# A change to a kernel

A Trainium2 kernel in raw Bass. Each change is traced through the code before it is run; then its result is given, and at the end why.

## The inputs

From the reference program:

~~~python
D_MODEL = 1024
BATCH = 1
SEQ = 1024
DEPTH = 1
MEM_LEN = 256
EPS = 1e-6
NEG = -1e30
MAX_POS_OFFSET = 4096
MLA_HEADS = 4
MLA_NOPE = 64
MLA_ROPE = 32
MLA_V = 64
MLA_Q_RANK = 192
MLA_KV_RANK = 128
MLA_OUT = MLA_HEADS * MLA_V
ROPE_THETA = 10000.0
LRU_WIDTH = 512
LRU_BLOCKS = 8
LRU_BLOCK = LRU_WIDTH // LRU_BLOCKS
CONV_W = 4
LRU_C = 8.0
DIFF_HEADS = 4
DIFF_DK = 32
DIFF_DV = 2 * DIFF_DK
DIFF_QK = DIFF_HEADS * 2 * DIFF_DK
DIFF_OUT = DIFF_HEADS * DIFF_DV
MIX_WIDTH = MLA_OUT + LRU_WIDTH + DIFF_OUT
IN_SPLITS = (
    MLA_Q_RANK,
    MLA_Q_RANK + MLA_KV_RANK,
    MLA_Q_RANK + MLA_KV_RANK + MLA_ROPE,
    MLA_Q_RANK + MLA_KV_RANK + MLA_ROPE + LRU_WIDTH,
    MLA_Q_RANK + MLA_KV_RANK + MLA_ROPE + 2 * LRU_WIDTH,
    MLA_Q_RANK + MLA_KV_RANK + MLA_ROPE + 2 * LRU_WIDTH + DIFF_QK,
    MLA_Q_RANK + MLA_KV_RANK + MLA_ROPE + 2 * LRU_WIDTH + 2 * DIFF_QK,
)
N_BUCKETS = 32
MAX_DIST = 128
CROSS_HEADS = 4
CROSS_DH = D_MODEL // CROSS_HEADS
~~~

The reference program's inputs, by name, type and shape:

~~~text
x: float32 [1, 1024, 1024]
mem: float32 [1, 256, 1024]
positions: int32 [1, 1024]
rel_bias: float32 [32, 4]
norm_mix: float32 [1, 1024]
w_in: float32 [1, 1024, 2144]
mla_q_norm: float32 [1, 192]
mla_w_uq: float32 [1, 192, 384]
mla_kv_norm: float32 [1, 128]
mla_w_ukv: float32 [1, 128, 512]
lru_conv_w: float32 [1, 4, 512]
lru_conv_b: float32 [1, 512]
lru_w_a: float32 [1, 8, 64, 64]
lru_b_a: float32 [1, 8, 64]
lru_w_x: float32 [1, 8, 64, 64]
lru_b_x: float32 [1, 8, 64]
lru_lambda: float32 [1, 512]
diff_lambda: float32 [1, 4, 32]
diff_norm: float32 [1, 64]
out_norm_mla: float32 [1, 256]
out_norm_lru: float32 [1, 512]
w_out: float32 [1, 1024, 1024]
norm_cross: float32 [1, 1024]
norm_mem: float32 [1, 1024]
w_cq: float32 [1, 1024, 1024]
w_ckv: float32 [1, 1024, 2048]
w_co: float32 [1, 1024, 1024]
norm_ffn: float32 [1, 1024]
peer_w_q: float32 [1, 1024, 1024]
peer_keys: float32 [1, 2, 128, 64]
peer_u: float32 [1, 16384, 1024]
peer_v: float32 [1, 16384, 1024]
norm_final: float32 [1024]
~~~

## The kernel

This version passes the check below. Parts that the changes do not touch are left out, as marked.

~~~python
import math
from contextlib import ExitStack
import concourse.bass as bass
import numpy as np
from concourse import mybir
F32 = mybir.dt.float32
I32 = mybir.dt.int32
U32 = mybir.dt.uint32
ALU = mybir.AluOpType
ACT = mybir.ActivationFunctionType
AX_X = mybir.AxisListType.X
P = 128
D = 1024
KT = D // P
SEQ = 1024
NB = SEQ // P
MEM = 256
MT = MEM // P
EPS = 1e-6
NEG = -1e30
MLA_H, NOPE, ROPE, MLA_V = 4, 64, 32, 64
Q_RANK, KV_RANK = 192, 128
MLA_SCALE = 1.0 / math.sqrt(NOPE + ROPE)
ROPE_THETA = 10000.0
LRU_W, LRU_G, CONV_W = 512, 64, 4
LT = LRU_W // P
DIFF_H, DK, DV = 4, 32, 64
DIFF_SCALE = 1.0 / math.sqrt(DK)
LAM_INIT = 0.8 - 0.6 * math.exp(-0.3 * 0)
CROSS_H = 4
CROSS_SCALE = 1.0 / math.sqrt(D // CROSS_H)
BUCKETS, MAX_DIST = 32, 128
HEADS, NKEYS, TOPK = 8, 128, 16
EXPERTS = HEADS * TOPK
HALF = 512
# ... lines 36 to 42 stand in the diff
BLOCK_SLICES = 2 * (IN_TILES + 4 * KT)
W_SHIFT = (-MEM_SLICES) % W_RING
BAND = 2 * SEQ - P
_COLS = [("mix", KT), ("cross", KT), ("mem", KT), ("ffn", KT), ("qn", 2), ("kvn", 1), ("yn", KT), ("conv_w", CONV_W * LT),
         ("conv_b", LT), ("gate_b", 2 * LT), ("lam", LT), ("freq", 1), ("sign", 1)]
COL, N_COLS = {}, 0
for _name, _n in _COLS:
    COL[_name] = N_COLS
    N_COLS += _n
def bucket_starts():
    exact = BUCKETS // 2
    out = [float(j) for j in range(1, exact + 1)]
    for j in range(1, BUCKETS - exact):
        out.append(float(math.ceil(exact * (MAX_DIST / exact) ** (j / (BUCKETS - exact)))))
    return out
TWO_PI_A = 6.28125
TWO_PI_B = float(np.float32(np.round((2 * math.pi - TWO_PI_A) * 2 ** 21) / 2 ** 21))
TWO_PI_C = 2 * math.pi - TWO_PI_A - TWO_PI_B
ROUND = 1.5 * 2.0 ** 23
PIECES = [("norm_mix", 1.5), ("project_0", 3.9), ("project_1", 5.9), ("project_2", 4.2), ("latents", 0.9),
          ("project_3", 4.2), ("project_4", 2.4), ("mla_up", 1.5), ("conv", 0.8), ("gates", 2.8), ("recur", 2.1),
          ("mla_0", 3.8), ("mla_1", 3.4), ("mla_2", 2.6), ("mla_3", 2.4), ("diff_0", 3.9), ("diff_1", 4.4),
          ("diff_2", 4.5), ("diff_3", 4.4), ("join", 1.4), ("mix_out", 8.9), ("norm_cross", 1.5), ("cross_q", 8.5),
          ("cross_scores", 0.8), ("cross_mix", 1.5), ("cross_out", 8.9), ("norm_ffn", 1.5), ("peer_q", 8.5),
          ("peer_scores", 1.5), ("top_0", 3.9), ("choose_0", 7.5), ("top_1", 5.0), ("choose_1", 9.0)]
FRONT_END = EXPERTS
def on_vector(j):
    return j % SHARE == SHARE - 1
def sum_index(j):
    return j - j // SHARE
def spans():
    total, done, out = sum(n for _, n in PIECES), 0, []
    for name, n in PIECES:
        out.append((name, FRONT_END * done / total, FRONT_END * (done + n) / total))
# ... lines 77 to 86 stand in the diff
FIRST = EXPERTS // 2
# ... lines 88 to 94 stand in the diff
        def pb(name, cols):
            return ctx.enter_context(nc.psum_tensor(name, [P, cols], F32))
# ... lines 97 to 103 stand in the diff
        cols = sb("cols", [P, N_COLS])
        ffn_row = sb("ffn_row", [P, D])
        wuq = sb("wuq", [P, 2, MLA_H * P])
        wukv = sb("wukv", [P, 2, MLA_H * NOPE])
        wgate = sb("wgate", [P, 2, LT, P])
        keys = sb("keys", [P, 2 * NKEYS])
        mem_k = sb("mem_k", [P, KT, MEM])
        mem_v = sb("mem_v", [P, MT, D])
        k_mla = sb("k_mla", [NOPE + ROPE, MLA_H, SEQ])
        v_mla = sb("v_mla", [P, NB, MLA_H * MLA_V])
        k_diff = sb("k_diff", [P, 2, SEQ])
        v_diff = sb("v_diff", [P, NB, DIFF_H * DV])
        x_next = sb("x_next", [P, D])
        x_cur = sb("x_cur", [P, D])
        h_cur = sb("h_cur", [P, D])
        xs = sb("xs", [P, D])
        hT = sb("hT", [P, KT, P])
        e0 = sb("e0", [P, D])
        e1 = sb("e1", [P, D])
        pT = sb("pT", [P, KT, P])
        bias_t = sb("bias_t", [P, 2, SEQ])
        x_in = bias_t[:, 1, :]
        feat_a = sb("feat_a", [P, KT * P])
        feat_b = sb("feat_b", [P, KT * P])
        conv_in = sb("conv_in", [P, LT, P + CONV_W - 1])
        rope_t = sb("rope_t", [NOPE + ROPE, 2, P])
        k_swap = sb("k_swap", [NOPE + ROPE, P])
        h_last = sb("h_last", [P, LT])
        small = sb("small", [P, 128])
        gates_c = sb("gates_c", [P, 2 * LT])
        lru_c = sb("lru_c", [P, 2 * LT])
        lam_t = sb("lam_t", [P, 8])
        pos_i = sb("pos_i", [P, NB], I32)
        pos_q = sb("pos_q", [P, NB])
# ... lines 138 to 145 stand in the diff
        coef = acts
        diag = sb("diag", [P, 4, P])
        out_stat = sb("out_stat", [P, 8])
        latent = feat_a[:, 0:3 * P].rearrange("p (a t) -> p a t", a=3)
        latent_n = feat_a[:, 3 * P:6 * P].rearrange("p (a t) -> p a t", a=3)
        q_diff = feat_a[:, 6 * P:8 * P].rearrange("p (a t) -> p a t", a=2)
        q_mla = feat_b[:, 0:4 * P].rearrange("p (a t) -> p a t", a=4)
        gelu_g = feat_b[:, 4 * P:8 * P].rearrange("p (a t) -> p a t", a=4)
        feat_q = feat_a[:, :].rearrange("p (a t) -> p a t", a=KT)
        cross_oT = feat_b[:, :].rearrange("p (a t) -> p a t", a=KT)
        lru_x = e0[:, 0:512].rearrange("p (a t) -> p a t", a=LT)
        lru_a = e0[:, 512:1024].rearrange("p (a t) -> p a t", a=LT)
        lru_t = e1[:, 0:512].rearrange("p (a t) -> p a t", a=LT)
        lru_i = e1[:, 512:1024].rearrange("p (a t) -> p a t", a=LT)
        table = dots[:, 0:BUCKETS * DIFF_H]
        steps_t = acts[:, 0:(BUCKETS - 1) * DIFF_H]
        top_v = feat_b[:, 0:256].rearrange("p (a k) -> p a k", k=TOPK)
        top_i = feat_b[:, 256:512].bitcast(U32).rearrange("p (a k) -> p a k", k=TOPK)
        top_f = feat_b[:, 512:768].rearrange("p (a k) -> p a k", k=TOPK)
        best_v = feat_b[:, 768:896].rearrange("p (a k) -> p a k", k=TOPK)
        best_i = feat_b[:, 896:1024].bitcast(U32).rearrange("p (a k) -> p a k", k=TOPK)
        pick = pT[:, 0:4, :]
        pick_i = pT[:, 4:6, :].bitcast(U32)
        ids_next, g_next = pT[:, 6, :].bitcast(U32), pT[:, 7, :]
        mem_t = rows[:, 14:16, :].rearrange("p a (k m) -> p (a k) m", m=MEM)
        near = SEQ - 2 * P
        band = [rows[:, 2 * h:2 * h + 2, :].rearrange("p a c -> p (a c)") for h in range(DIFF_H + 1)]
        ahead = rows[:, 13, :]
        gap, dist, hidden = ahead[:, 0:256], ahead[:, 256:512], ahead[:, 512:768]
        ps_sum = pb("ps_sum", D)
        ps_p = [pb("ps_p0", 512), pb("ps_p1", 512)]
        ps_s = pb("ps_s", D)
# ... lines 178 to 180 left out
        cols_in, rows_in, pos_in, mem_in = sem("cols_in"), sem("rows_in"), sem("pos_in"), sem("mem_in")
        consts_in = sem("consts_in")
        w_landed = [sem(f"w_landed{i}") for i in range(W_RING)]
        w_used = sem("w_used")
        consts_made = sem("consts_made")
        ones_made = sem("ones_made")
        ahead_made = sem("ahead_made")
        dve_step, act_step, pool_step = sem("dve_step"), sem("act_step"), sem("pool_step")
        band_step, near_step, any_step, top_step = (sem(n) for n in ("band_step", "near_step", "any_step", "top_step"))
        pre = {n: sem("pre_" + n) for n in
               ("square", "xs", "turned", "memT", "k_out", "v_out", "abs", "exp", "lamsum",
                "lamexp", "rope_arg", "rope_done", "rope_stored", "band", "stored", "flag", "steps", "gaps", "near")}
        x_landed, rope_landed = sem("x_landed"), sem("rope_landed")
        bias_landed, bias_used = [sem("bias_landed0"), sem("bias_landed1")], sem("bias_used")
        handed = sem("handed")
        squared, scaled, turned, hT_made = sem("squared"), sem("scaled"), sem("turned"), sem("hT_made")
        proj_out = [sem(f"proj_out{g}") for g in range(5)]
        lat_sq, lat_sum, lat_n = sem("lat_sq"), sem("lat_sum"), sem("lat_n")
        up_q, up_k, up_v, q_swap, q_nope, q_rope, k_rope, kv_out = (sem(n) for n in (
            "up_q", "up_k", "up_v", "q_swap", "q_nope", "q_rope", "k_rope", "kv_out"))
        conv_done, gate_ps, gate_out, decay_out, root_in, root_out = (sem(n) for n in (
            "conv_done", "gate_ps", "gate_out", "decay_out", "root_in", "root_out"))
        lru_sq, lru_sum, lru_done = sem("lru_sq"), sem("lru_sum"), sem("lru_done")
        s_ps, s_max, s_exp, w_done = sem("s_ps"), sem("s_max"), sem("s_exp"), sem("w_done")
        p_turned, pT_made, pv_ps = sem("p_turned"), sem("pT_made"), sem("pv_ps")
        y_made, y_turned, yT_made = sem("y_made"), sem("y_turned"), sem("yT_made")
        out_added = sem("out_added")
        q_out = sem("q_out")
        c_ps, c_max, c_exp, c_norm, c_turned, c_pT, co_ps, co_out = (sem(n) for n in (
            "c_ps", "c_max", "c_exp", "c_norm", "c_turned", "c_pT", "co_ps", "co_out"))
# ... lines 211 to 219 stand in the diff
        fin_sum, fin_sq, fin_made, fin_stored = sem("fin_sum"), sem("fin_sq"), sem("fin_made"), sem("fin_stored")
        class Steps:
            def __init__(self, semaphore):
                self.sem, self.origin, self.n = semaphore, 0, 0
            def start(self, origin):
                self.origin, self.n = origin, 0
            def note(self, ins):
                ins.then_inc(self.sem, 1)
                self.n += 1
            def settle(self, eng):
                eng.wait_ge(self.sem, self.origin + self.n)
            def run(self, eng, ins):
                self.note(ins)
                self.settle(eng)
        def ge(eng, semaphore, value):
            if isinstance(value, int) and value <= 0:
                return
            eng.wait_ge(semaphore, value)
# ... lines 238 to 243 left out
        class Pace:
            def __init__(self, position):
                self.position, self.at, self.bp = position, 0, None
                self.first = self.last = 0
            def start(self, bp):
                self.at, self.bp = 0, bp
            def to(self, r):
                if self.bp is not None:
                    for p in range(self.at, r):
                        self.position(self.bp, p)
# ... lines 254 to 262 left out
        def counter(eng, name):
            reg = eng.alloc_register(name)
            eng.reg_mov(reg, 0)
            return reg
        wide = [NB]
        def key_tiles(b):
            return 2 if isinstance(b, int) else wide[0]
        def wait_more(eng, semaphore, waited, n):
            eng.wait_ge(semaphore, eng.snap(waited) + n)
            eng.reg_add(waited, waited, n)
        block = ctx.enter_context(nc.Block())
        @block.sync
        def _(sp):
            def load_w(i, n):
                slot = (i + W_SHIFT) % W_RING if isinstance(n, int) and n < MEM_SLICES else (i - MEM_SLICES) % W_RING
                ge(sp, w_used, n - W_RING + 1)
# ... lines 279 to 284 left out
            sp.dma_start(rows[:, 11, :].bitcast(I32), positions.partition_broadcast(P)).then_inc(pos_in, 16)
            sp.dma_start(pos_i[:, :], pos_cols).then_inc(pos_in, 16)
            sp.dma_start(table[:, :], rel_bias.partition_broadcast(P)).then_inc(rows_in, 16)
            sp.dma_start(g_cur[:, 0:4 * DK], diff_lambda.partition_broadcast(P)).then_inc(rows_in, 16)
# ... lines 289 to 303 left out
            def store_mask():
# ... lines 305 to 311 left out
                with sp.Else():
                    for reg, value in ((row_at, 0), (col_at, 0), (row_step, P), (col_step, 0)):
                        sp.reg_mov(reg, value)
                    with sp.Fori(0, NB) as b:
                        for h in range(DIFF_H + 1):
                            sp.wait_ge(ones_made, 1)
                            sp.wait_ge(pre["band"], b * (DIFF_H + 1) + (h + 1))
                            sp.dma_start(bias_d[h, bass.ds(b * P, P), 0:SEQ], rows[:, h, :]).then_inc(pre["stored"], 16)
                    sp.wait_ge(pre["stored"], 16 * NB * (DIFF_H + 1))
                sp.nop()
            def store_band(h, n):
                sp.dma_start(bias_d[h, 0:P, :], rows[:, 2 * h:2 * h + 2, :].rearrange("p a c -> p (a c)")[:, 0:BAND])\
                  .then_inc(pre["stored"], 16)
                sp.wait_ge(pre["stored"], 16 * n)
            def store_biases():
# ... lines 327 to 331 left out
                with sp.Else():
                    sp.nop()
                sp.nop()
# ... lines 335 to 337 left out
            def load_bias(b, h):
                turn = (h + 1) % (DIFF_H + 1)
                at, left = sp.snap(row_at, min_val=0, max_val=SEQ - P), sp.snap(col_at, min_val=0, max_val=SEQ - P)
# ... lines 341 to 343 left out
                else:
                    ge(sp, bias_used, b * (DIFF_H + 1) + max(turn - 1, 0))
                sp.dma_start(bias_t[:, turn % 2, :], bias_d[h, bass.ds(at, P), bass.ds(left, SEQ)]).then_inc(bias_landed[turn % 2], 16)
# ... lines 347 to 349 left out
            def load_x(b):
# ... lines 351 to 353 left out
                ge(sp, bias_used, b * (DIFF_H + 1) - 1)
                sp.dma_start(x_in[:, :], x[bass.ds(b * P, P), :]).then_inc(x_landed, 16)
            def load_rope(b):
                sp.wait_ge(ones_made, 1)
                ge(sp, q_rope, b)
                ge(sp, k_rope, b)
                sp.dma_start(rope_t[NOPE:NOPE + ROPE, :, :],
                             rope_d[:, :, bass.ds(b * P, P)].rearrange("c r t -> r c t")).then_inc(rope_landed, 16)
# ... lines 362 to 391 left out
            def load_gain(b):
                sp.wait_ge(ones_made, 1)
                sp.wait_ge(ids_handed, 2 * b + 2)
                sp.dma_start(e1[:, :], final_gain.partition_broadcast(P)).then_inc(gain_landed, 16)
            pace = Pace(None)
            pace.run(front, 0)
            with sp.Fori(1, NB) as b:
                pace.run(front, b)
                load_gain(b)
            sp.wait_ge(fin_stored, 16 * NB)
        @block.gpsimd
        def _(pool):
            pool.memset(ident[:, :], 0.0).then_inc(pool_step, 1)
            pool.iota(iota_i[:, :], [[1, TOPK]], base=0, channel_multiplier=0).then_inc(consts_made, 1)
            pool.iota(rows[:, 13, :].bitcast(I32), [[1, SEQ]], base=0, channel_multiplier=-1).then_inc(consts_made, 1)
            pool.wait_ge(pool_step, 1)
            pool.affine_select(out=ident[:, :], in_=ident[:, :], compare_op=ALU.not_equal, fill=1.0, base=0,
# ... lines 409 to 442 stand in the diff
                wait()
                for j, start in enumerate(bucket_starts()):
                    for m, h in zip(mask, heads):
                        add(pool.tensor_scalar(m, dist, start, steps_t[:, j * DIFF_H + h:j * DIFF_H + h + 1], ALU.is_ge, ALU.mult))
                    wait()
                    for m, d in zip(mask, dst):
                        add(pool.tensor_tensor(d, d, m, ALU.add))
                    wait()
            pool.wait_ge(consts_made, 3)
            pool.tensor_copy(ahead, ahead.bitcast(I32)).then_inc(ahead_made, 1)
            pool.wait_ge(ahead_made, 1)
            pool.wait_ge(pre["steps"], 1)
            pool.wait_ge(pre["flag"], 1)
            jumps = pool.alloc_register("jumps_pool")
            pool.reg_load(jumps, flag[0:1, 0:1])
            with pool.If_eq(jumps, 0):
                band_steps = Steps(band_step)
                mask = [rows[:, 10, h * 256:(h + 1) * 256] for h in range(DIFF_H)]
# ... lines 461 to 468 left out
                pool.nop().then_inc(pre["gaps"], 1)
# ... lines 470 to 478 left out
            with pool.Else():
                dist_any, hidden_any = rows[:, 5, :], rows[:, 11, :]
                mask = [rows[:, 6 + h, :] for h in range(DIFF_H)]
                tiles = [rows[:, h, :] for h in range(DIFF_H + 1)]
                first_ahead, own = lam_t[:, 6:7], lam_t[:, 7:8]
                any_waited, noted = counter(pool, "any_waited"), [0]
# ... lines 485 to 490 left out
                stored_waited = counter(pool, "stored_waited")
# ... lines 492 to 494 left out
                with pool.Fori(0, NB) as b:
                    add(pool.tensor_copy(own, pos_q[:, bass.ds(b, 1)]))
                    wait()
                    add(pool.tensor_scalar(dist_any, rows[:, 12, :], own, -1.0, ALU.subtract, ALU.mult))
                    wait()
                    add(pool.tensor_scalar(dist_any, dist_any, 0.0, None, ALU.max))
                    add(pool.memset(tiles[DIFF_H], 0.0))
                    wait()
                    bias_of(add, wait, dist_any, mask, tiles[0:DIFF_H], range(DIFF_H))
                    add(pool.tensor_scalar(hidden_any, ahead, first_ahead, NEG, ALU.is_gt, ALU.mult))
                    wait()
                    add(pool.tensor_scalar(first_ahead, first_ahead, float(P), None, ALU.add))
                    wait()
                    for h in range(DIFF_H + 1):
                        pool.tensor_tensor(tiles[h], tiles[h], hidden_any, ALU.add).then_inc(pre["band"], 1)
                    wait_more(pool, pre["stored"], stored_waited, 16 * (DIFF_H + 1))
# ... lines 511 to 524 stand in the diff
        def _(pe):
            def mem_slice(i):
                slot = (i + W_SHIFT) % W_RING
                before = sum(1 for j in range(i) if (j + W_SHIFT) % W_RING == slot)
                pe.wait_ge(w_landed[slot], 16 * (before + 1))
                return w_ring[:, slot, :]
            uses0 = [sum(1 for j in range(MEM_SLICES) if (j + W_SHIFT) % W_RING == s) for s in range(W_RING)]
            def block_slice(b, i):
                slot = i % W_RING
                pe.wait_ge(w_landed[slot], 16 * (BLOCK_SLICES // W_RING) * b + 16 * (uses0[slot] + i // W_RING + 1))
                return w_ring[:, slot, :]
            pe.wait_ge(consts_made, 3)
            for t in range(MT):
                pe.wait_ge(pre["xs"], t + 1)
                for g in range(2):
                    if t:
                        pe.wait_ge(pre["memT"], 2 * (t - 1) + g + 1)
# ... lines 542 to 545 left out
            for f in range(KT):
                if f >= 4 and f % 2 == 0:
                    pe.wait_ge(pre["k_out"], f // 2 - 1)
                for half in range(2):
                    w = mem_slice(2 * f + half).rearrange("p (k c) -> p k c", k=4)
                    for k in range(4):
                        kt = 4 * half + k
# ... lines 553 to 571 left out
            def col_tile(b, i, dst):
                for half in range(2):
                    w = block_slice(b, 2 * i + half).rearrange("p (k c) -> p k c", k=4)
                    for k in range(4):
                        kt = 4 * half + k
                        ins = pe.matmul(dst, w[:, k, :], hT[:, kt, :], start=(kt == 0), stop=(kt == KT - 1))
                    ins.then_inc(w_used, 1)
            def project(b, g, first, n):
# ... lines 580 to 583 left out
                for i in range(n):
# ... lines 585 to 588 left out
                    else:
                        for half in range(2):
                            w = block_slice(b, 2 * (first + i) + half).rearrange("p (k c) -> p k c", k=4)
                            for k in range(4):
                                kt = 4 * half + k
# ... lines 594 to 638 left out
            def scores(b, n):
                ge(pe, s_max, 12 * b + n)
                for c0, c1 in key_spans(b):
                    if n < MLA_H:
                        ins = pe.matmul(ps_s[:, c0:c1], q_mla[0:NOPE + ROPE, n, :], k_mla[:, n, c0:c1], start=True, stop=True)
                    else:
                        half = n - MLA_H
                        r = DK * (half % 4)
                        ins = pe.matmul(ps_s[:, c0:c1], q_diff[r:r + DK, half // 4, :], k_diff[r:r + DK, half // 4, c0:c1],
# ... lines 648 to 735 left out
                        ins = pe.matmul(ps_s[:, h * 2 * NKEYS:(h + 1) * 2 * NKEYS], feat_q[:, 4 * g + h, :], keys[:, :],
                                        start=True, stop=True)
                    ins.then_inc(k_ps, 1)
            front = {
                "norm_mix": lambda b: turn_x(b, 0), "latents": latents, "mla_up": mla_up, "gates": gates, "recur": recur,
                "join": join, "mix_out": mix_out, "norm_cross": lambda b: turn_x(b, 1),
                "cross_q": lambda b: queries(b, 0, 25), "cross_scores": cross_scores, "cross_mix": cross_mix,
                "cross_out": cross_out, "norm_ffn": lambda b: turn_x(b, 2), "peer_q": lambda b: queries(b, 1, 41),
                "peer_scores": peer_scores,
            }
            for g, (first, n) in enumerate([(0, 3), (3, 4), (7, 4), (11, 4), (15, 2)]):
                front[f"project_{g}"] = lambda b, g=g, first=first, n=n: project(b, g, first, n)
            for h in range(4):
                front[f"mla_{h}"] = lambda b, h=h: mla(b, h)
                front[f"diff_{h}"] = lambda b, h=h: diff(b, h)
            def add_row(bp, p):
                j = p - SUM_LAG
# ... lines 753 to 759 stand in the diff
                        ins = pe.matmul(ps_sum[:, c * 512:(c + 1) * 512], diag[:, n % 4, :], v_rows[:, j % G_RING, c * 512:(c + 1) * 512],
                                        start=(n == 0), stop=(n == SUM_ROWS - 1), skip_group_check=True)
                    ins.then_inc(v_used, 1)
            pace = Pace(add_row)
            pe.nop().then_inc(v_used, SUM_SLOTS)
            pe.wait_ge(consts_in, 80)
            pe.wait_ge(ones_made, 1)
            pace.run(front, 0)
            for first, last, wide[0] in LOOPS:
                with pe.Fori(first, last) as b:
                    pace.start(b - 1)
                    pace.run(front, b)
                    pace.to(END)
            pace.start(NB - 1)
            pace.to(END)
        @block.scalar
        def _(act):
            def copy(dst, src, scale=1.0):
                return act.activation(dst, src, ACT.Copy, scale=scale)
            def square_x(b, n):
                if n == 0:
                    act.wait_ge(x_landed, 16 * b + 16)
                    ge(act, handed, b)
# ... lines 783 to 799 left out
            for c in range(2):
# ... lines 801 to 804 left out
                if c == 0:
                    act.nop().then_inc(pre["rope_done"], 1)
# ... lines 807 to 820 left out
            def project_1(b):
# ... lines 822 to 824 left out
                copy(k_diff[:, :, bass.ds(b * P, P)], ps_p[1][:, 2 * P:4 * P].rearrange("p (a t) -> p a t", a=2)).then_inc(proj_out[1], 1)
# ... lines 826 to 833 left out
            def project_4(b):
                pace.part(1)
                act.wait_ge(w_used, products(b, 34))
                copy(v_diff[:, bass.ds(b, 1), :].rearrange("p a c -> p (a c)"), ps_p[0][:, 0:2 * P]).then_inc(proj_out[4], 1)
            def mla_up(b):
# ... lines 839 to 842 left out
                copy(k_mla[0:NOPE, :, bass.ds(b * P, P)], ps_p[0][0:NOPE, :].rearrange("p (a t) -> p a t", a=MLA_H)).then_inc(kv_out, 1)
                act.wait_ge(up_v, b + 1)
                copy(v_mla[:, bass.ds(b, 1), :].rearrange("p a c -> p (a c)"), ps_t[1][:, 0:MLA_H * MLA_V]).then_inc(kv_out, 1)
# ... lines 846 to 906 left out
                for g in range(2):
                    act.wait_ge(k_ps, 2 * b + g + 1)
                    copy((e0, e1)[g][:, :], ps_s[:, :]).then_inc(k_out, 1)
            def choose(b):
                pace.part(0.5)
                act.wait_ge(g_arg, b + 1)
                act.activation(g_next[:, :], g_next[:, :], ACT.Exp).then_inc(g_exp, 1)
            front = {
                "norm_mix": lambda b: None if isinstance(b, int) else square_x(b, 0), "project_0": project_0, "project_1": project_1, "project_2": project_2,
                "project_3": project_3, "project_4": project_4, "mla_up": mla_up, "gates": gates,
                "norm_cross": lambda b: square_x(b, 1), "cross_q": lambda b: queries(b, 0), "cross_scores": cross_scores,
                "cross_mix": cross_mix, "norm_ffn": lambda b: square_x(b, 2), "peer_q": lambda b: queries(b, 1),
                "peer_scores": peer_scores, "choose_1": choose,
            }
            for h in range(4):
                front[f"mla_{h}"] = lambda b, h=h: mla(b, h)
                front[f"diff_{h}"] = lambda b, h=h: diff(b, h)
# ... lines 924 to 930 stand in the diff
                    n = sum_index(j)
                    if j % STEP == 0:
                        act.wait_ge(coef_made, bp * STEPS + (j // STEP + 1))
                    act.wait_ge(v_used, bp * SUM_ROWS + (n + SUM_SLOTS - 3))
                    act.activation(diag[:, n % 4, :], ident[:, :], ACT.Copy, scale=coef[:, j:j + 1]).then_inc(diag_made, 1)
            def finish(bp):
                act.wait_ge(fin_sum, bp + 1)
                act.activation(e0[:, :], x_cur[:, :], ACT.Square, accum_out=out_stat[:, 0:1]).then_inc(fin_sq, 1)
                act.wait_ge(ones_made, 1)
                act.wait_ge(fin_made, bp + 1)
                act.dma_start(out[bass.ds(bp * P, P), :], x_cur[:, :]).then_inc(fin_stored, 16)
            pace = Pace(position)
            pace.run(front, 0)
            for first, last, wide[0] in LOOPS:
                with act.Fori(first, last) as b:
                    pace.start(b - 1)
                    pace.run(front, b)
                    pace.to(END)
                    finish(b - 1)
            pace.start(NB - 1)
            pace.to(END)
            finish(NB - 1)
        @block.vector
        def _(dve):
            steps = Steps(dve_step)
            scores_waited, keys_waited, top_waited = (counter(dve, n) for n in ("scores_waited", "keys_waited", "top_waited"))
# ... lines 957 to 967 left out
            for t in range(MT):
                dve.wait_ge(pre["square"], t + 1)
                run(dve.tensor_scalar(small[:, 2:3], small[:, t:t + 1], 1.0 / D, EPS, ALU.mult, ALU.add))
# ... lines 971 to 988 left out
            pos_k = rows[:, 11, :]
            run(dve.tensor_copy(pos_q[:, :], pos_i[:, :]))
            run(dve.tensor_copy(rows[:, 12, :], pos_k.bitcast(I32)))
            pos_k = rows[:, 12, :]
            run(dve.tensor_tensor(rows[:, 11, 0:SEQ - 1], pos_k[:, 1:], pos_k[:, 0:SEQ - 1], ALU.subtract))
            run(dve.tensor_scalar(rows[:, 11, 0:SEQ - 1], rows[:, 11, 0:SEQ - 1], 1.0, None, ALU.not_equal))
            run(dve.tensor_reduce(small[:, 5:6], rows[:, 11, 0:SEQ - 1], AX_X, ALU.max))
            run(dve.tensor_copy(flag[:, :], small[:, 5:6]))
            dve.nop().then_inc(pre["flag"], 1)
            r = slice(NOPE, NOPE + ROPE)
            angle, turns = rows[r, 11, :], e0[r, :]
            run(dve.tensor_scalar(angle, pos_k[r, :], cols[r, COL["freq"]:COL["freq"] + 1], None, ALU.mult))
            for c, t in enumerate((x_cur[r, :], h_cur[r, :])):
# ... lines 1002 to 1009 left out
                pi = float(np.nextafter(np.float32(math.pi), np.float32(0)))
                run(dve.tensor_scalar(t, t, pi, -pi, ALU.min, ALU.max))
                dve.nop().then_inc(pre["rope_arg"], 1)
# ... lines 1013 to 1033 left out
            def near_biases(heads):
# ... lines 1035 to 1049 left out
                with dve.Else():
                    dve.nop()
                dve.nop()
            def scale_x(b, n):
                pace.part(0.3)
                dve.wait_ge(squared, 3 * b + n + 1)
                run(dve.tensor_scalar(small[:, 4:5], small[:, n:n + 1], 1.0 / D, EPS, ALU.mult, ALU.add))
# ... lines 1057 to 1086 left out
            def mla_up(b):
# ... lines 1088 to 1091 left out
                dve.tensor_tensor(k_mla[rr, :, bass.ds(b * P, P)], bc(pT[rr, 3:4, :], [ROPE, MLA_H, P]),
# ... lines 1093 to 1147 left out
            def mla(b, h):
# ... lines 1149 to 1154 left out
                if h == MLA_H - 2:
                    dve.nop().then_inc(bias_used, 1)
            def diff(b, h):
# ... lines 1158 to 1165 left out
                dve.nop().then_inc(bias_used, 1)
# ... lines 1167 to 1237 left out
            def choose(b, g):
# ... lines 1239 to 1257 left out
                run(dve.tensor_copy(pick[:, 0:2, c4], pick_i[:, :, c4]))
                for c in range(2):
                    pace.part(0.5 + 0.25 * c)
                    place = pick[:, c, c4].rearrange("p (h k) -> p h k", h=4)
                    found = pick[:, 2 + c, c4].rearrange("p (h k) -> p h k", h=4)
                    run(dve.tensor_tensor(pairs, bc(place.unsqueeze(3), wide_shape),
                                          bc(iota_f[:, :].unsqueeze(1).unsqueeze(1), wide_shape), ALU.is_equal))
                    pace.part(0.58 + 0.25 * c)
                    run(dve.tensor_tensor(pairs, pairs, bc(tf[:, hs, c, :].unsqueeze(2), wide_shape), ALU.mult))
                    pace.part(0.66 + 0.25 * c)
                    run(dve.tensor_reduce(found, pairs, AX_X, ALU.add))
                run(dve.scalar_tensor_tensor(ids_next[:, c4], pick[:, 2, c4], float(NKEYS), pick[:, 3, c4], ALU.mult, ALU.add))
                if g == 0:
                    hand_first_ids(b)
                    return
                dve.wait_ge(g_exp, b + 1)
                run(dve.tensor_reduce(small[:, 106:106 + HEADS], g3, AX_X, ALU.add))
# ... lines 1275 to 1297 stand in the diff
                "recur": recur, "join": join, "mix_out": lambda b: add_out(b, 34), "norm_cross": lambda b: norm(b, 1, "cross"),
                "cross_scores": cross_scores, "cross_mix": cross_mix, "cross_out": lambda b: add_out(b, 66),
                "norm_ffn": lambda b: norm(b, 2, "ffn"), "top_0": lambda b: top(b, 0), "top_1": lambda b: top(b, 1),
                "choose_0": lambda b: choose(b, 0), "choose_1": lambda b: choose(b, 1),
            }
            for h in range(4):
# ... lines 1304 to 1310 stand in the diff
                if EARLY <= p < EXPERTS:
                    multiply_row(bp, p)
                if EXPERTS <= p < EXPERTS + EARLY and not isinstance(bp, int):
# ... lines 1314 to 1320 stand in the diff
                       .then_inc(v_added, 1)
                done = p - GATE_LAG
                if done >= STEP and done % STEP == 0 and done <= EXPERTS:
                    s = done // STEP - 1
                    dve.wait_ge(acts_made, bp * STEPS + s + 1)
                    a = slice(s * STEP, (s + 1) * STEP)
                    dve.tensor_tensor(coef[:, a], g_cur[:, a], acts[:, a], ALU.mult).then_inc(coef_made, 1)
            def finish(bp):
                dve.wait_ge(v_used, bp * SUM_ROWS + (SUM_ROWS + SUM_SLOTS))
                dve.wait_ge(v_added, bp * (EXPERTS // SHARE) + (EXPERTS + G_RING) // SHARE)
                dve.tensor_tensor(x_cur[:, :], x_cur[:, :], ps_sum[:, :], ALU.add).then_inc(fin_sum, 1)
                dve.wait_ge(fin_sq, bp + 1)
                run(dve.tensor_scalar(out_stat[:, 1:2], out_stat[:, 0:1], 1.0 / D, EPS, ALU.mult, ALU.add))
                rsqrt(out_stat[:, 2:3], out_stat[:, 1:2], out_stat[:, 3:4])
                dve.wait_ge(gain_landed, 16 * bp + (0 if isinstance(bp, int) else 16))
                dve.scalar_tensor_tensor(x_cur[:, :], x_cur[:, :], out_stat[:, 2:3], e1[:, :], ALU.mult, ALU.mult)\
# ... lines 1337 to 1343 stand in the diff
            scale_x(0, 0)
            scale_steps += steps.n
            near_biases(range(VECTOR_HEADS - 1))
            prologue_steps = steps.n - scale_steps
            pace.run(front, 0)
            hand_ids(0)
            for p in range(EARLY):
                multiply_row(0, p)
            hand_over(0)
            first_steps = steps.n - prologue_steps
            finish_steps = 12
            for first, last, wide[0] in LOOPS:
                with dve.Fori(first, last) as b:
                    steps.start(b * (first_steps + finish_steps) + (prologue_steps - finish_steps))
                    pace.start(b - 1)
                    pace.run(front, b)
                    hand_ids(b)
# ... lines 1361 to 1364 left out
            pace.start(NB - 1)
            steps.start(prologue_steps + NB * first_steps + (NB - 1) * finish_steps)
            pace.to(END)
            finish(NB - 1)
def kernel(x, mem, positions, rel_bias, norm_mix, w_in, mla_q_norm, mla_w_uq, mla_kv_norm, mla_w_ukv, lru_conv_w, lru_conv_b,
           lru_w_a, lru_b_a, lru_w_x, lru_b_x, lru_lambda, diff_lambda, diff_norm, out_norm_mla, out_norm_lru, w_out,
           norm_cross, norm_mem, w_cq, w_ckv, w_co, norm_ffn, peer_w_q, peer_keys, peer_u, peer_v, norm_final):
    import concourse.bacc as bacc
    from concourse.bass_utils import run_bass_kernel_spmd
    A = np.asarray
    def column_slices(w):
        n = w.shape[1] // P
        return w.reshape(2, 4, P, n, P).transpose(3, 0, 2, 1, 4).reshape(2 * n, P, HALF)
    def row_slices(w):
        return w.reshape(KT, P, 2, HALF).transpose(2, 0, 1, 3).reshape(2 * KT, P, HALF)
    def swapped(w):
        return np.concatenate([w[..., ROPE // 2:], w[..., :ROPE // 2]], axis=-1)
    w = A(w_in)[0]
    at = np.cumsum([0, Q_RANK, KV_RANK, ROPE, LRU_W, LRU_W, 256, 256, 256])
    c_q, c_kv, k_r, x_l, g_l, q_d, k_d, v_d = (w[:, at[i]:at[i + 1]] for i in range(8))
    w_in_own = np.concatenate([c_q, k_r, swapped(k_r), c_kv, q_d, k_d, x_l, g_l, v_d], axis=1)
    ckv = A(w_ckv)[0]
    wstream = np.concatenate([column_slices(ckv[:, :D]), row_slices(ckv[:, D:]), column_slices(w_in_own), row_slices(A(w_out)[0]),
                              column_slices(A(w_cq)[0]), row_slices(A(w_co)[0]), column_slices(A(peer_w_q)[0])])
    columns = np.zeros((P, N_COLS), np.float32)
    def put(name, a, rows=P):
        a = A(a).reshape(-1, rows).T
        columns[0:rows, COL[name]:COL[name] + a.shape[1]] = a
# ... lines 1393 to 1395 left out
    columns[:, COL["qn"]] = A(mla_q_norm)[0, 0:P]
    columns[0:Q_RANK - P, COL["qn"] + 1] = A(mla_q_norm)[0, P:]
    dn = A(diff_norm)[0]
    put("yn", np.concatenate([A(out_norm_mla)[0], A(out_norm_lru)[0], dn, dn, dn, dn]))
    put("gate_b", np.concatenate([A(lru_b_a).reshape(-1), A(lru_b_x).reshape(-1)]))
    freq = np.float32(ROPE_THETA) ** (-np.arange(0, ROPE, 2, dtype=np.float32) / np.float32(ROPE))
    columns[NOPE:NOPE + ROPE, COL["freq"]] = np.concatenate([freq, freq])
    columns[NOPE:NOPE + ROPE, COL["sign"]] = np.repeat(np.float32([-1, 1]), ROPE // 2)
    uq = A(mla_w_uq)[0].reshape(Q_RANK, MLA_H, NOPE + ROPE)
    uq = np.concatenate([uq, swapped(uq[:, :, NOPE:])], axis=2).reshape(Q_RANK, MLA_H * P)
    w_uq = np.zeros((P, 2, MLA_H * P), np.float32)
    w_uq[:, 0] = uq[0:P]
    w_uq[0:Q_RANK - P, 1] = uq[P:]
    ukv = A(mla_w_ukv)[0].reshape(KV_RANK, MLA_H, 2, NOPE)
    w_ukv = ukv.transpose(0, 2, 1, 3).reshape(KV_RANK, 2, MLA_H * NOPE)
    w_gates = np.zeros((P, 2, LT, P), np.float32)
    for a, g in enumerate((A(lru_w_a)[0], A(lru_w_x)[0])):
        for i in range(LRU_W // LRU_G):
            r = (i % 2) * LRU_G
            w_gates[r:r + LRU_G, a, i // 2, r:r + LRU_G] = g[i]
    pk = A(peer_keys)[0]
    keys_t = np.zeros((P, 2 * NKEYS), np.float32)
    keys_t[0:64, 0:NKEYS] = pk[0].T
    keys_t[64:128, NKEYS:] = pk[1].T
    ins = {
# ... lines 1421 to 1428 stand in the diff
    aps = {k: nc.dram_tensor("in_" + k, v.shape, mybir.dt.from_np(v.dtype), kind="ExternalInput").ap() for k, v in ins.items()}
    out = nc.dram_tensor("out", (SEQ, D), F32, kind="ExternalOutput").ap()
    program(nc, *aps.values(), out)
    r = run_bass_kernel_spmd(nc, [{"in_" + k: v for k, v in ins.items()}], core_ids=[0])
    return r.results[0]["out"].reshape(1, SEQ, D)
~~~

## The check

Each version is built for the chip and then run in the instruction-level simulator with its race detector on. The run must end, and the outputs must be finite and agree with the reference within bounds. A version can fail by a data race, a semaphore race, a deadlock, NaN or inf, wrong values, a read of memory that it has not written, or a refusal by the build. The simulator fills memory that was never written with NaN and refuses most reads of bytes that still belong to an earlier tile. The race detector takes semaphore waits and drains, with what follows from them, as order. Queue order serves between TensorE's matmuls and transposes, except in the row-tile case below; on another engine it does not order a compute instruction's write after an earlier compute instruction's read, whatever the distance. It also counts as data races, when nothing orders them, two engines on one PSUM bank and 32-partition quadrant, reads included; two matmuls from different row tiles of one tiling mode into one bank and quadrant; and two Pool instructions in which different Q7 cores both read or both write the same 16 partitions, the cores being counted from each operand's start partition. A wait on an engine's compute instruction covers its earlier compute instructions. Most reads of SBUF or PSUM bytes last written under another tensor's name are refused, padding included.

## Change 1, to the kernel above

~~~diff
--- before.py
+++ after.py
@@ -36,7 +36,7 @@
 VECTOR_HEADS = 3
 W_RING = 7
 G_RING = 8
-STEP = 8
+STEP = 2
 STEPS = EXPERTS // STEP
 IN_TILES = 17
 MEM_SLICES = 4 * KT
@@ -77,10 +77,9 @@
         done += n
     return out
 LOOPS = [(1, 4, 4), (4, 6, 6), (6, NB, NB)]
-GATE_LAG = 1
-DIAG_LAG = STEP + 2
-SUM_LAG = STEP + 3
-GATHER_LAG = STEP + 4
+GATE_LAG = 0
+DIAG_LAG = STEP
+SUM_LAG = STEP + 1
 SHARE = 8
 SUM_ROWS = EXPERTS - EXPERTS // SHARE
 SUM_SLOTS = G_RING - G_RING // SHARE
@@ -88,7 +87,7 @@
 EARLY = G_RING
 END = EXPERTS + SUM_LAG
 def program(nc, x, wstream, columns, w_uq, w_ukv, w_gates, keys_t, ffn_gain, final_gain, mem, positions, pos_cols,
-            rel_bias, diff_lambda, peer_u, peer_v, out):
+            rel_bias, diff_lambda, peer_uv, out):
     with ExitStack() as ctx:
         def sb(name, shape, dt=F32):
             return ctx.enter_context(nc.sbuf_tensor(name, shape, dt))
@@ -97,7 +96,8 @@
         def sem(name):
             return ctx.enter_context(nc.semaphore(name))
         rows = sb("rows", [P, 2 * G_RING, D])
-        u_rows, v_rows = rows[:, 0:G_RING, :], rows[:, G_RING:2 * G_RING, :]
+        uv_rows = rows[:, :, :].rearrange("p (s c) d -> p s (c d)", c=2)
+        u_rows, v_rows = uv_rows[:, :, 0:D], uv_rows[:, :, D:2 * D]
         w_ring = sb("w_ring", [P, W_RING, HALF])
         ident = sb("ident", [P, P])
         ones = sb("ones", [P, P])
@@ -138,8 +138,7 @@
         flag = sb("flag", [P, 1], I32)
         iota_i = sb("iota_i", [P, TOPK], I32)
         iota_f = sb("iota_f", [P, TOPK])
-        ids_u = sb("ids_u", [P, EXPERTS], U32)
-        ids_v = sb("ids_v", [P, EXPERTS], U32)
+        ids = sb("ids", [P, EXPERTS], U32)
         g_cur = sb("g_cur", [P, EXPERTS])
         dots = sb("dots", [P, EXPERTS])
         acts = sb("acts", [P, EXPERTS])
@@ -211,9 +210,8 @@
         k_ps, k_out = sem("key_ps"), sem("key_out")
         g_arg, g_exp = sem("g_arg"), sem("g_exp")
         x_copied, gain_landed = sem("x_copied"), sem("gain_landed")
-        x_handed, ids_handed, v_ids_handed = sem("x_handed"), sem("ids_handed"), sem("v_ids_handed")
-        u_landed = [sem(f"u_landed{i}") for i in range(G_RING)]
-        v_landed = [sem(f"v_landed{i}") for i in range(G_RING)]
+        x_handed, ids_handed = sem("x_handed"), sem("ids_handed")
+        landed = [sem(f"landed{i}") for i in range(G_RING)]
         u_used, v_used = sem("u_used"), sem("v_used")
         v_added = sem("v_added")
         acts_made, coef_made, diag_made = sem("acts_made"), sem("coef_made"), sem("diag_made")
@@ -409,34 +407,19 @@
                                pattern=[[-1, P]], channel_multiplier=1).then_inc(consts_made, 1)
             for t in (k_mla, v_mla, k_diff, v_diff, conv_in, h_last):
                 pool.memset(t[tuple(slice(None) for _ in t.shape)], 0.0).then_inc(consts_made, 1)
-            u_waited, v_waited, v_added_waited, ids_waited, v_ids_waited = (counter(pool, n) for n in (
-                "u_waited", "v_waited", "v_added_waited", "ids_waited", "v_ids_waited"))
-            def gather_u(j):
-                wait_more(pool, u_used, u_waited, 1)
-                pool.indirect_dma_start(u_rows[:, j % G_RING, :], None, peer_u,
-                                        bass.IndirectOffsetOnAxis(ap=ids_u[:, j:j + 1], axis=0)).then_inc(u_landed[j % G_RING], 16)
-            def gather_v(j):
+            v_waited, v_added_waited, ids_waited = (counter(pool, n) for n in ("v_waited", "v_added_waited", "ids_waited"))
+            def gather(j):
                 if on_vector(j):
                     wait_more(pool, v_added, v_added_waited, 1)
                 else:
                     wait_more(pool, v_used, v_waited, 1)
-                pool.indirect_dma_start(v_rows[:, j % G_RING, :], None, peer_v,
-                                        bass.IndirectOffsetOnAxis(ap=ids_v[:, j:j + 1], axis=0)).then_inc(v_landed[j % G_RING], 16)
-            def retrieve(more):
-                wait_more(pool, ids_handed, ids_waited, 1)
-                for i in range(G_RING, EXPERTS):
-                    gather_u(i)
-                    if i == GATHER_LAG:
-                        wait_more(pool, v_ids_handed, v_ids_waited, 1)
-                    if i >= GATHER_LAG:
-                        gather_v(i - GATHER_LAG)
-                for j in range(EXPERTS - GATHER_LAG, EXPERTS):
-                    k = j - (EXPERTS - GATHER_LAG)
-                    if more and k == 0:
-                        wait_more(pool, ids_handed, ids_waited, 1)
-                    if more and k < G_RING:
-                        gather_u(k)
-                    gather_v(j)
+                pool.indirect_dma_start(uv_rows[:, j % G_RING, :], None, peer_uv,
+                                        bass.IndirectOffsetOnAxis(ap=ids[:, j:j + 1], axis=0)).then_inc(landed[j % G_RING], 16)
+            def retrieve(b):
+                for half in range(2):
+                    wait_more(pool, ids_handed, ids_waited, 1)
+                    for j in range(half * FIRST, (half + 1) * FIRST):
+                        gather(j)
             def bias_of(add, wait, dist, mask, dst, heads):
                 for d, h in zip(dst, heads):
                     add(pool.tensor_scalar(d, dist, 0.0, table[:, h:h + 1], ALU.mult, ALU.add))
@@ -511,14 +494,9 @@
             pool.nop()
             pool.wait_ge(pre["rope_done"], 2)
             pool.wait_ge(pre["v_out"], 4)
-            wait_more(pool, ids_handed, ids_waited, 1)
-            for k in range(G_RING):
-                gather_u(k)
-            with pool.Fori(0, NB - 1):
-                retrieve(True)
-            retrieve(False)
-            u_last, v_last, v_added_last = pool.snap(u_waited), pool.snap(v_waited), pool.snap(v_added_waited)
-            pool.wait_ge(u_used, u_last)
+            with pool.Fori(0, NB) as b:
+                retrieve(b)
+            v_last, v_added_last = pool.snap(v_waited), pool.snap(v_added_waited)
             pool.wait_ge(v_used, v_last)
             pool.wait_ge(v_added, v_added_last)
         @block.tensor
@@ -753,7 +731,7 @@
                 if j >= 0 and not on_vector(j):
                     n = sum_index(j)
                     pe.wait_ge(diag_made, bp * SUM_ROWS + n + 1)
-                    pe.wait_ge(v_landed[j % G_RING], bp * (16 * EXPERTS // G_RING) + 16 * (j // G_RING + 1))
+                    pe.wait_ge(landed[j % G_RING], bp * (16 * EXPERTS // G_RING) + 16 * (j // G_RING + 1))
                     if j == 0:
                         ge(pe, fin_sum, bp)
                     for c in range(2):
@@ -924,7 +902,7 @@
             def position(bp, p):
                 if p % STEP == STEP - 1 and p < EXPERTS:
                     s = p // STEP
-                    act.wait_ge(u_used, bp * EXPERTS + (G_RING + (s + 1) * STEP))
+                    act.wait_ge(u_used, bp * EXPERTS + (s + 1) * STEP)
                     act.activation(acts[:, s * STEP:(s + 1) * STEP], dots[:, s * STEP:(s + 1) * STEP], ACT.Gelu).then_inc(acts_made, 1)
                 j = p - DIAG_LAG
                 if 0 <= j < EXPERTS and not on_vector(j):
@@ -1275,23 +1253,20 @@
                 run(dve.reciprocal(small[:, 114:114 + HEADS], small[:, 106:106 + HEADS]))
                 run(dve.tensor_tensor(g3, g3, bc(small[:, 114:114 + HEADS].unsqueeze(2), [P, HEADS, TOPK]), ALU.mult))
             def hand_first_ids(b):
-                dve.tensor_copy(ids_u[:, 0:FIRST], ids_next[:, 0:FIRST]).then_inc(ids_handed, 1)
+                dve.tensor_copy(ids[:, 0:FIRST], ids_next[:, 0:FIRST]).then_inc(ids_handed, 1)
             def hand_ids(b):
                 if isinstance(b, int):
                     dve.wait_ge(pre["rope_stored"], 32)
-                dve.wait_ge(u_used, b * EXPERTS + G_RING)
-                dve.tensor_copy(ids_u[:, FIRST:], ids_next[:, FIRST:]).then_inc(ids_handed, 1)
+                ge(dve, u_used, b * EXPERTS)
+                dve.tensor_copy(ids[:, FIRST:], ids_next[:, FIRST:]).then_inc(ids_handed, 1)
                 dve.tensor_tensor(h_cur[:, :], xs[:, :], ffn_row[:, :], ALU.mult).then_inc(handed, 1)
                 dve.wait_ge(handed, b + 1)
             def hand_over(b):
-                dve.wait_ge(v_used, b * SUM_ROWS + SUM_SLOTS)
-                dve.tensor_copy(ids_v[:, :], ids_next[:, :]).then_inc(v_ids_handed, 1)
                 ge(dve, coef_made, b * STEPS)
                 steps.note(dve.tensor_copy(g_cur[:, :], g_next[:, :]))
                 ge(dve, fin_stored, 16 * b)
                 dve.tensor_copy(x_cur[:, :], x_next[:, :]).then_inc(x_handed, 1)
                 dve.wait_ge(x_handed, b + 1)
-                dve.wait_ge(v_ids_handed, b + 1)
                 steps.settle(dve)
             front = {
                 "norm_mix": lambda b: norm(b, 0, "mix"), "latents": latents, "mla_up": mla_up, "conv": conv, "gates": gates,
@@ -1304,7 +1279,7 @@
                 front[f"mla_{h}"] = lambda b, h=h: mla(b, h)
                 front[f"diff_{h}"] = lambda b, h=h: diff(b, h)
             def multiply_row(bp, p):
-                dve.wait_ge(u_landed[p % G_RING], bp * (16 * EXPERTS // G_RING) + 16 * (p // G_RING + 1))
+                dve.wait_ge(landed[p % G_RING], bp * (16 * EXPERTS // G_RING) + 16 * (p // G_RING + 1))
                 row = u_rows[:, p % G_RING, :]
                 dve.tensor_tensor_reduce(row, row, h_cur[:, :], 1.0, 0.0, ALU.mult, ALU.add, dots[:, p:p + 1]).then_inc(u_used, 1)
             def position(bp, p):
@@ -1314,7 +1289,6 @@
                     multiply_row(bp + 1, p - EXPERTS)
                 j = p - SUM_LAG
                 if j >= 0 and on_vector(j):
-                    dve.wait_ge(v_landed[j % G_RING], bp * (16 * EXPERTS // G_RING) + 16 * (j // G_RING + 1))
                     dve.wait_ge(v_added, bp * (EXPERTS // SHARE) + (j + G_RING) // SHARE)
                     dve.wait_ge(coef_made, bp * STEPS + (j // STEP + 1))
                     dve.scalar_tensor_tensor(x_cur[:, :], v_rows[:, j % G_RING, :], coef[:, j:j + 1], x_cur[:, :], ALU.mult, ALU.add)\
@@ -1337,7 +1311,6 @@
                    .then_inc(fin_made, 1)
             dve.wait_ge(consts_in, 80)
             dve.wait_ge(consts_made, 9)
-            dve.nop().then_inc(u_used, G_RING)
             dve.nop().then_inc(v_added, G_RING // SHARE)
             pace = Pace(position)
             scale_steps = -steps.n
@@ -1421,8 +1394,8 @@
         "x": A(x)[0], "wstream": wstream, "columns": columns, "w_uq": w_uq, "w_ukv": w_ukv, "w_gates": w_gates, "keys_t": keys_t,
         "ffn_gain": A(norm_ffn)[0], "final_gain": A(norm_final), "mem": A(mem)[0], "positions": A(positions)[0],
         "pos_cols": A(positions)[0].reshape(NB, P).T,
-        "rel_bias": A(rel_bias).reshape(-1), "diff_lambda": A(diff_lambda)[0].reshape(-1), "peer_u": A(peer_u)[0],
-        "peer_v": A(peer_v)[0],
+        "rel_bias": A(rel_bias).reshape(-1), "diff_lambda": A(diff_lambda)[0].reshape(-1),
+        "peer_uv": np.concatenate([A(peer_u)[0], A(peer_v)[0]], axis=1),
     }
     ins = {k: np.ascontiguousarray(v) for k, v in ins.items()}
     nc = bacc.Bacc("TRN2", target_bir_lowering=False, num_devices=1)
~~~

### Trace

1. The hunks, in order.
- `STEP` goes 8 to 2, so `STEPS` goes 16 to 64.
- `GATE_LAG` 1 to 0, `DIAG_LAG` 10 to 2, `SUM_LAG` 11 to 3; `GATHER_LAG` is removed. `END = EXPERTS + SUM_LAG` is a context line and goes 139 to 131. `EARLY = G_RING` stays 8.
- `peer_u` and `peer_v` become `peer_uv`, 2048 columns wide.
- `rows` is viewed as eight slots of 2048 floats; u is the first half and v the second.
- `ids_u`, `ids_v` become `ids`; `u_landed`, `v_landed` become `landed`; `v_ids_handed` is gone.
- Pool: one `gather(j)` per row, in two halves of 64, with no `u_used` wait.
- PE waits on `landed`.
- ACT waits `u_used >= bp*128 + (s+1)*STEP` without the 8 seed.
- DVE: ids copies go to `ids`; `hand_over` loses the `v_used` and `v_ids_handed` waits; `multiply_row` waits on `landed`; the vector sum loses its landed wait; the nop adding 8 to `u_used` is removed.
- Host: `peer_uv` is a concatenation along axis 1.

2. Shapes. `rows` is [128, 16, 1024]; `"p (s c) d -> p s (c d)"` with c=2 gives [128, 8, 2048], contiguous. Slot s covers old rows 2s and 2s+1. The gather destination has 2048 elements per partition and the source row has 2048, so they agree. `ids[:, j:j+1]` is uint32 like the old tables. Space shrinks by one [P,128] tile.

3. Does the ring refill too early without the `u_used` wait? Seeds are `v_used` 7 and `v_added` 1. Gather 8 is the eighth non-vector gather, waiting `v_used >= 8`, which is row 0 summed by PE. That matmul needs `diag_made`, which needs `coef_made`, which needs `acts_made`, which needs `u_used` for row 0. The DVE in-place write on `u_rows[:, 0]` is therefore ordered ahead. Gather 15 waits `v_added >= 2`, the DVE sum of row 7, later on the same engine than multiply 7, and a wait on an engine's compute instruction covers its earlier compute instructions. The refill is ordered.

4. Does the vector sum read v before it lands? Its own landed wait is gone, but in block 0 DVE already executed `dve.wait_ge(landed[p % G_RING], ...)` for row j in `multiply_row`, and u and v arrive in one DMA. That closes it there. PE's wait on `landed[j % 8]` for row j cannot be met by another fill, because the next fill of that slot comes after this row's `v_used`.

5. Overwrite of `ids`. `hand_first_ids(b)` runs in `choose_0`, which by the piece weights ends near position 114; rows 0..63 of the previous block were awaited through `landed` by position 63. `hand_ids(b)` awaits `u_used >= 128*b`, which for b=1 is 8 prologue rows plus rows 8..127 = 128. Block 0 and the first trip satisfy this.

6. Early use of `rows`. Slots 4..7 (old rows 8..15) can now be filled from `choose_0` of block 0. They held band 4, masks, `ahead` and `mem_t`. Pool waits `pre["rope_done"]` and `pre["v_out"] >= 4`, and the `ids_handed` increment follows `near_biases` and the whole block 0 attention on DVE. The storing lines of the band are partly left out; the printed `store_band` waits on its stores before going on. Nothing printed exposes an access.

7. Block 0 through the ring, trip b=1, bp=0. DVE position 2: `done = 2`, s=0, waits `acts_made >= 1`; ACT position 1 needs `u_used >= 2` and 8 are present. ACT position 2 makes diag 0; PE position 3 sums row 0; gather 8 follows; DVE position 8 waits for row 8. DVE is five positions beyond the PE position it needs, so the ring turns. The `diag` wait for n is `n + 4` with seed 7: that is row n-4 used, right for four diag slots. The last coef, s=63, is made at position 128, inside END=131; the last sum, j=127, is at position 130, also inside.

8. What else depends on END? The DVE position has:
`if EXPERTS <= p < EXPERTS + EARLY and not isinstance(bp, int): multiply_row(bp + 1, p - EXPERTS)`.
It covers p = 128..135 and multiplies rows 0..7 of the next block. `pace.to(END)` runs `range(self.at, r)`, thus at most p = 130. With END=139 all eight were met. With END=131 only p = 128, 129, 130 are met: rows 0, 1, 2. The next block's own positions multiply only for `EARLY <= p < EXPERTS`, from p = 8. So who multiplies rows 3..7? The prologue loop `for p in range(EARLY): multiply_row(0, p)` is for block 0 only. Lines 1361 to 1364 are left out, but they are unchanged, and in the passing version positions 128..135 already did these eight rows, so an unconditional second multiply there would have miscounted `u_used`. Rows 3..7 of block 1 are never multiplied.

9. Counts of `u_used`. After prologue: 8. After block 0 rows 8..127: 128. After p = 128..130 in trip b=1: 131.

10. Trip b=2, bp=1. DVE position 2: waits `acts_made >= 65`; ACT position 1 waits `u_used >= 128 + 2 = 130`, met by 131. DVE position 4: s=1, waits `acts_made >= 66`. ACT position 3 waits `u_used >= 128 + 4 = 132`. The value is 131, and DVE's next increment is row 8 at position 8, behind its own wait at position 4. ACT waits for DVE and DVE waits for ACT: a closed cycle on every schedule. This lies in the first `LOOPS` entry (1..4), trip 2.

11. Does something fail before that? `h_cur` is rewritten after all of DVE's reads counted by `u_used`; `acts[:, 0:2]` is rewritten by Gelu at bp=1 only after rows 0 and 1 of block 1 landed, which follows PE's rows 120 and 121 and thus ACT's old diag reads. `dots[:, 0:3]` is rewritten after `acts_made` for those columns was awaited. `g_cur` is copied after `coef_made >= 64*b`, `x_cur` after `fin_stored`. In trip 1 nothing reads an unlanded row. Tighter pacing of ACT and PE against the front pieces depends partly on unprinted `Pace` lines; a trouble there would also be a stall.

12. Weighing. The missed rows 3..7 are certain and come at block 1, position 4, before any output of block 1 could be compared. The merged ring, the ids copies and the removed landed wait all close for block 0. The forecast is a hang: ACT at `u_used >= 132` with 131 reached, DVE at `acts_made >= 66`, with PE and Pool starving behind them.

Verdict before the run: it deadlocks (chance of passing: 3 in 100).

### Result

The version deadlocked.

~~~text
DeadlockException: Deadlock detected!
simulate(): machine quiescent with 7 timeline(s) still parked — deadlock:
  Core 0: ACT waits for DVE, DVE waits for ACT.
  The program has branches, so an instruction said to be still to come may never run.
  Core 0: ACT is stuck at I-8931 (Activation, kernel.py:906): u_used (Sem213) is 131 and must be >= 132. DVE I-20398 (ISA, kernel.py:1284) adds 1 on each pass of its loop, and DVE is stuck in that loop at I-14107; 488 more instructions would add to it.
  Core 0: DVE is stuck at I-14107 (TensorTensor, kernel.py:1301): acts_made (Sem216) is 65 and must be >= 66. ACT I-8916 (Activation, kernel.py:906) adds 1 on each pass of its loop, and ACT is stuck in that loop at I-8931; 255 more instructions would add to it.
  Core 0: PE is stuck at I-3885 (EventSemaphore, just before kernel.py:738): diag_made (Sem218) is 113 and must be >= 114. ACT I-8927 (Activation, kernel.py:913) adds 1 on each pass of its loop, and ACT is stuck in that loop at I-8931; 447 more instructions would add to it.
  Core 0: PL is stuck at I-1977 (RegisterAlu, just before kernel.py:416): v_used (Sem214) is 120 and must be >= 121. PE I-3871 (Matmult, kernel.py:738) adds 1 on each pass of its loop, and PE is stuck in that loop at I-3885; 447 more instructions would add to it.
  Core 0: SP is stuck at I-565 (DMACopy, kernel.py:277): w_used (Sem112) is 234 and must be >= 235. PE I-3839 (Matmult, kernel.py:555) adds 1 on each pass of its loop, and PE is stuck in that loop at I-3885; 293 more instructions would add to it.
~~~

## Trying a fix

Steps 8 to 10 found it: `END` 131 drops rows 3 to 7 of block 1, so `u_used` stops at 131 below ACT's 132 and `acts_made` at 65 below DVE's 66. `END` must reach `EXPERTS + EARLY`, with `add_row` bounded because its `j` would then pass 127.

~~~diff
--- before.py
+++ after.py
@@ -86,5 +86,5 @@
 FIRST = EXPERTS // 2
 EARLY = G_RING
-END = EXPERTS + SUM_LAG
+END = EXPERTS + max(SUM_LAG, EARLY)
 def program(nc, x, wstream, columns, w_uq, w_ukv, w_gates, keys_t, ffn_gain, final_gain, mem, positions, pos_cols,
             rel_bias, diff_lambda, peer_uv, out):
@@ -729,5 +729,5 @@
             def add_row(bp, p):
                 j = p - SUM_LAG
-                if j >= 0 and not on_vector(j):
+                if 0 <= j < EXPERTS and not on_vector(j):
                     n = sum_index(j)
                     pe.wait_ge(diag_made, bp * SUM_ROWS + n + 1)
~~~

`END` becomes 136, so positions 128 to 135 multiply all eight early rows and `u_used` reaches 128*b + 8. PE's bound keeps 112 sums per block; DVE's `j` ends at 132, where `on_vector` gives none. Row 127 is summed at position 130, before position 135 needs its slot. Trip 1 already turned the ring. The remaining risk is a race or stall in later trips or unprinted lines. Chance of passing: 85 in 100.

The patched version passed the check.

The pass confirms that all eight early rows are multiplied, and the check finds no second fault in the later trips; the patched version was not run on a chip. The patch cures the fault and keeps the short lags, at the price of five more positions per block. The bound in `add_row` was not tested alone. DVE's `if j >= 0 and on_vector(j):` still has no upper bound, harmless while `j` stays below 135.

## Why change 1 failed

The governing rule comes from the code: `END` must reach both `EXPERTS + SUM_LAG` and `EXPERTS + EARLY`. Before the change the longer `SUM_LAG` of 11 covered `EARLY`, 8, so `END` met both. A chip would hang too (not run): the cycle lies in the program's own waits, and the Trainium skill's page on debugging hangs lists unsatisfiable waits as a cause.

The trace in hindsight. The forecast was right. Step 8 decided it by asking what else depends on `END`, and steps 9 and 10 gave the counts that the message prints. Recounted, other numbers stand too: the piece weights sum to 128 with `choose_0` ending at 114, gather 8 waits for `v_used` 8, and the last coefficient comes at position 128.

Step 8 inferred that the left-out end of the trip adds no multiply; the printed count of `u_used` bears that out. Step 6 rested partly on left-out band lines, and step 11 left the pacing open because of unprinted `Pace` lines. The patched version's pass, with those lines unchanged, shows that the check finds no fault there.

To carry over. When a change shortens a pipeline's lag and the loop's end derives from it, recount every position range that runs past the block's last item, here `EXPERTS + EARLY` against `END`. Follow the handover into the second trip, because a prologue that does the early rows in full hides the gap in the first.
